# A change to a kernel

A Trainium2 kernel in raw Bass. Each change is traced through the code before it is run; then its result is given, and at the end why.

## The inputs

From the reference program:

~~~python
D_MODEL = 1024
BATCH = 1
SEQ = 1024
DEPTH = 1
HEAD_DIM = 64
D_MIX = D_MODEL
D_CONV = D_MIX // 2
D_ATTN = D_MIX - D_CONV
N_HEADS = D_ATTN // HEAD_DIM
CONV_WIDTH = 3
DILATED_BRANCHES = ((128, 1), (512, 4), (2048, 16))
BLOCK = 128
D_FF = ((-(-8 * D_MODEL // 3) + 255) // 256) * 256
D_IN = 3 * D_CONV + 3 * D_ATTN
EPS = 1e-6
N_META = 16
GRID_W = 64
Q_BLOCK = 128
A_HEADS = 8
A_HEAD_DIM = 64
A_QK_WIDTH = A_HEADS * 2 * A_HEAD_DIM
A_V_WIDTH = A_HEADS * 2 * A_HEAD_DIM
B_HEADS = 8
B_KV_HEADS = 2
B_GROUP = B_HEADS // B_KV_HEADS
B_HEAD_DIM = 128
B_Q_WIDTH = B_HEADS * B_HEAD_DIM
B_KV_WIDTH = B_KV_HEADS * B_HEAD_DIM
ROPE_THETA = 10000.0
SPLITS = (A_QK_WIDTH, A_QK_WIDTH, A_V_WIDTH, B_Q_WIDTH, B_KV_WIDTH, B_KV_WIDTH, D_MODEL, D_MODEL)
IN_WIDTH = sum(SPLITS)
N_EXPERTS = 16
EXPERT_FF = 512
CAPACITY_FACTOR = 2
_drawn_inputs = setup_inputs
def setup_inputs(seed=0):
    out = dict(first_inputs(seed))
    for name, value in second_inputs(seed + 1).items():
        if name != "x":
            out[name + "_2"] = value
    return out
def setup_inputs(seed=0):
    import zlib
    import numpy as np
    out = dict(_drawn_inputs(seed))
    spreads = {}
    factors = {'g_mix_2': 4.924,
     'lambda_q1_2': 8.0,
     'lambda_k1_2': 4.605,
     'lambda_q2_2': 4.027,
     'lambda_k2_2': 3.119,
     'g_subln_2': 8.0,
     'g_qnorm_2': 8.0,
     'g_knorm_2': 8.0,
     'g_ffn_2': 5.292}
    for name, (base, spread) in spreads.items():
        noise = np.random.default_rng([zlib.crc32(name.encode()), seed]).standard_normal(out[name].shape)
        drawn = base * np.exp(spread * noise) if base else spread * noise
        out[name] = __import__('jax').numpy.asarray(drawn.astype(out[name].dtype))
    for name, factor in factors.items():
        out[name] = (out[name] * factor).astype(out[name].dtype)
    return out
~~~

## The kernel

This version passes the check below. Parts that the changes do not touch are left out, as marked.

~~~python
from contextlib import ExitStack
import concourse.bass as bass
import numpy as np
from concourse import mybir
F32 = mybir.dt.float32
F32R = mybir.dt.float32r
U32 = mybir.dt.uint32
ALU = mybir.AluOpType
ACT = mybir.ActivationFunctionType
AX = mybir.AxisListType.X
P = 128
D = 1024
KD = D // P
T1 = 1024
META = 16
T2 = T1 + META
CH = 348
TP = 3 * CH
NT = T1 // P
BANK = 512
# ... lines 21 to 31 left out
HEADS = 8
KV = 2
GROUP = HEADS // KV
HB = 128
# ... lines 36 to 47 left out
NE = 16
# ... lines 49 to 56 left out
CREDIT = 1
# ... lines 58 to 89 left out
def build(nc, A, out):
    ctx = ExitStack()
    with ctx:
        base = [-(-nc.sbuf_base // 64) * 64]
        def at(name, shape, offset, dt=F32):
# ... lines 95 to 97 left out
        def put(name, shape, dt=F32):
            t = at(name, shape, base[0], dt)
            base[0] += -(-size(shape) // 32) * 32
            return t
        class Overlay:
            def __init__(self, start, end):
                self.at, self.end = start, end
            def put(self, name, shape, dt=F32):
                t = at(name, shape, self.at, dt)
                self.at += -(-size(shape) // 32) * 32
                assert self.at <= self.end, (name, self.at, self.end)
                return t
# ... lines 110 to 116 left out
        g_heads = put("g_heads_sb", [P, 3])
        G_Q8, G_SUBI, G_QNS = range(3)
        lams = put("lams_sb", [P, 4, HD])
        lam_sm = put("lam_small", [P, 8])
# ... lines 121 to 126 stand in the diff
        w_hi = [at(f"w_hi{j}", [P, KD, P], ring0 + (2 + j) * 4096, F32R) for j in range(2)]
        w_lo = [at(f"w_lo{j}", [P, KD, P], ring0 + (4 + j) * 4096, F32R) for j in range(2)]
        uT_at = base[0]
        put("normed", [P, KD, TP])
# ... lines 131 to 168 left out
        u2_hi = at("u2_hi", [P, KD, TP], uT_at, F32R)
        u2_lo = at("u2_lo", [P, KD, TP], uT_at + whole, F32R)
# ... lines 171 to 188 left out
        kmeta = o.put("kmeta", [P, 2 * META])
        qTa = o.put("qTa", [P, TP])
# ... lines 191 to 193 left out
        EA = [[o.put(f"EA{j}{m}", [P, T2]) for m in range(2)] for j in range(2)]
        vTa = EA[1][0]
# ... lines 196 to 203 left out
        obT = o.put("obT", [P, HEADS, TP])
        ob_end = o.at
        raw_b, sq_b, cos_b, sd_b, rs_b = (o.put(n, [P, TP]) for n in ("raw_b", "sq_b", "cos_part", "sd_b", "rs_b"))
        cos = o.put("cos_sb", [P, T2])
        sin = o.put("sin_sb", [P, T2])
        swapped = o.put("swapped", [P, T2])
        kTb = o.put("kTb", [P, T2])
        Vb = o.put("Vb", [P, NT + 1, HB])
        q_grp = o.put("q_grp", [P, GROUP, T2])
        qs = o.put("qs", [P, T2])
# ... lines 214 to 221 stand in the diff
        gate_b = at("gate_b", [P, KD, TP], ob_end)
        m_hi = at("m_hi", [P, KD, TP], ob_end, F32R)
        m_lo = at("m_lo", [P, KD, TP], yT_at, F32R)
        assert ob_end + whole <= yT_at
        uT = at("uT", [P, KD, TP], uT_at)
        xT2 = at("xT2", [P, KD, TP], uT_at + whole)
        h_row = [at(f"h_row{j}", [P, D], ring0 + j * 4096) for j in range(2)]
        u_row = [at(f"u_row{j}", [P, D], ring0 + 8192 + j * 4096) for j in range(2)]
        o = Overlay(scratch2, top)
# ... lines 231 to 233 left out
        xs = [o.put("xs_a", [P, D]), o.put("xs_b", [REST, D])]
        xsT = o.put("xsT", [P, KD, CAP])
        hidT = o.put("hidT", [P, EK, CAP])
# ... lines 237 to 243 stand in the diff
        where = o.put("where", [NE, 8 * ROUNDS], U32)
        where_f = o.put("where_f", [NE, 8 * ROUNDS])
        pick = [o.put("pick_a", [P, NE], U32), o.put("pick_b", [REST, NE], U32)]
        pick_g = [o.put("pick_g_a", [P, 1], U32), o.put("pick_g_b", [REST, 1], U32)]
        pick_s = [o.put("pick_s_a", [P, 1], U32), o.put("pick_s_b", [REST, 1], U32)]
        weight = [o.put("weight_a", [P, NE]), o.put("weight_b", [REST, NE])]
        fin = [at(f"fin{j}", [P, D], xT_at + j * 4096) for j in range(NT)]
        g_fin = at("g_fin", [P, D], uT_at)
        fin_sq = at("fin_sq", [P, D], uT_at + 4096)
        fin_s = at("fin_s", [P, 3, NT], uT_at + 8192)
        PS = ctx.enter_context(nc.psum_tensor("PS", [P, 8, BANK], F32))
        def bank(b, n=BANK, start=0, rows=P):
            return PS[0:rows, b, start:start + n]
        def banks(b, n, width):
            return PS[:, b:b + n, 0:width]
        def wide(b, n, rows=P):
            return PS[0:rows, :, :].rearrange("p b n -> p (b n)")[:, b * BANK:b * BANK + n]
# ... lines 261 to 280 left out
        S = {n: sem(n) for n in lasting}
# ... lines 282 to 284 left out
        N = {s: sem(f"norm_{s}") for s in ("sq", "acc", "ss", "sd", "r", "h")}
        bufs = [first_bufs, first_bufs, second_bufs, second_bufs]
        def norm_root(act, k, width, src, n_banks, w):
# ... lines 288 to 293 left out
            act.activation(sd[:, 0:width].rearrange("p (n w) -> p n w", w=w), banks(0, n_banks, w), ACT.Sqrt,
                           scale=1.0 / D, bias=eps[:, :]).then_inc(N["sd"], 1)
# ... lines 296 to 330 left out
        def seen(engine):
            engine.sem_inc(S["seen"], 1)
        mm = nc.tensor.matmul
        def turn(out, in_, k=P):
            return nc.tensor.transpose(out, in_, eye[0:k, 0:k])
        def project_split(pe, j, n, to, width, hi, lo, ready=None):
            pe.wait_ge(S["w_split"], n + 1)
            for c in range(KD):
                if ready is not None:
                    ready(c)
                for k, (w, src) in enumerate(((w_hi, hi), (w_hi, lo), (w_lo, hi))):
                    for b, to_bank in enumerate(to):
                        last = mm(bank(to_bank, width), w[j][:, c, :], src[:, c, b * width:(b + 1) * width], start=(c == 0 and k == 0),
                                  stop=(c == KD - 1 and k == 2))
            return last.then_inc(S["w_used"], 1)
# ... lines 346 to 387 left out
        with nc.Block() as block:
# ... lines 389 to 418 left out
            def _(act):
# ... lines 420 to 436 left out
                with act.Fori(0, DCT) as p:
# ... lines 438 to 454 left out
                    def exp(u):
# ... lines 456 to 459 left out
                        act.activation(E1[u % 4][:, 0:nk], E1[u % 4][:, 0:nk], ACT.Exp, scale=-1.0, bias=small[:, u % 4:u % 4 + 1],
                                       accum_out=small[:, 4 + u % 4:5 + u % 4]).then_inc(S["a1_e"], 1)
# ... lines 462 to 522 left out
            def _(dve):
# ... lines 524 to 542 left out
                with dve.Fori(0, DCT) as p:
# ... lines 544 to 570 left out
                    def scores(s):
                        t, kc = chunks[s]
                        k0, k1 = kc * BANK, min((kc + 1) * BANK, (t + 1) * P)
                        for a in range(2):
                            u = 2 * t + a
                            part, low = small[:, 20 + u % 4:21 + u % 4], small[:, u % 4:u % 4 + 1]
                            if a == 0:
                                dve.wait_ge(S["a1_s"], NS * p + s + 1)
                            if u >= 4 and kc == 0:
                                dve.wait_ge(S["a1_t"], NU * p + last_turn[u - 4] + 1)
                            if kc:
                                dve.wait_ge(S["a1_max"], 2 * NS * p + 2 * (s - 1) + a + 1)
                            seen(dve)
                            dve.tensor_tensor_reduce(E1[u % 4][:, k0:k1], bank(2 * (s % 2) + a, k1 - k0), bias1[:, T1 - (t + 1) * P + k0:T1 - (t + 1) * P + k1],
                                                     -1.0, part if kc else BIG, ALU.add, ALU.min, low if s == last_chunk[t] else part).then_inc(S["a1_max"], 1)
                    def result(u):
                        dve.wait_ge(S["a1_e"], 16 * p + u + 1)
                        dve.reciprocal(small[:, 16 + u % 4:17 + u % 4], small[:, 4 + u % 4:5 + u % 4]).then_inc(S["a1_rd"], 1)
                        dve.wait_ge(S["a1_rd"], 16 * p + u + 1)
                        dve.wait_ge(S["a1_o"], NU * p + last_turn[u] + 1)
                        dve.tensor_scalar(y_tok[:, u // 2, bass.ds(p * P + (u % 2) * HD, HD)], bank(7, HD), small[:, 16 + u % 4:17 + u % 4],
                                          None, ALU.mult).then_inc(S["a1_y"], 1)
# ... lines 593 to 678 left out
            def _(pe):
# ... lines 680 to 699 left out
                with pe.Fori(0, DCT) as p:
# ... lines 701 to 722 left out
                    def scores(s):
                        t, kc = chunks[s]
                        k0, k1 = kc * BANK, min((kc + 1) * BANK, (t + 1) * P)
                        if s == 0:
                            pe.wait_ge(S["a1_qn"], 2 * p + 2)
                        if s >= 2:
                            pe.wait_ge(S["a1_max"], 2 * NS * p + 2 * (s - 2) + 2)
                        for a in range(2):
                            r = slice(a * HD, (a + 1) * HD)
                            last = mm(bank(2 * (s % 2) + a, k1 - k0), qT1[r, t * P:(t + 1) * P], kT1[r, k0:k1], start=True, stop=True)
                        last.then_inc(S["a1_s"], 1)
                    def taken(step):
                        pe.wait_ge(S["a1_pt_a" if step % 2 else "a1_pt_d"], NU // 2 * p + step // 2 + 1)
                    def turn_probs(step):
                        u, kc = turns[step]
                        if kc == 0:
                            pe.wait_ge(S["a1_e"], 16 * p + u + 1)
                        if step >= 3:
                            taken(step - 3)
                        elif step == 2:
                            pe.wait_ge(S["a1_vs"], 2 * p + 1)
                        for j in range(4 * kc, min(4 * kc + 4, u // 2 + 1)):
                            last = turn(bank(4 + step % 3, P, (j % 4) * P), E1[u % 4][:, j * P:(j + 1) * P])
                        last.then_inc(S["a1_t"], 1)
                    def values(step):
                        u, kc = turns[step]
                        t, a = u // 2, u % 2
                        taken(step)
                        if step == 0:
                            pe.wait_ge(S["a1_vs"], 2 * p + 2)
                        elif kc == 0:
                            pe.wait_ge(S["a1_y"], 16 * p + u + CREDIT)
                        for j in range(4 * kc, min(4 * kc + 4, t + 1)):
                            last = mm(bank(7, HD), PT1[step % 4][:, j % 4, :], V1[:, j, a * HD:(a + 1) * HD], start=(j == 0), stop=(j == t))
                        last.then_inc(S["a1_o"], 1)
# ... lines 758 to 784 left out
                with pe.Fori(0, NF // 2) as i:
                    for j in range(2):
                        pe.wait_ge(S["up_h"], 2 * i + j - 1 + 2 * CREDIT)
                        ready = None if j else lambda c: pe.wait_ge(S["n_lo"], KD + c + 1)
# ... lines 789 to 818 left out
                norm_sum(pe, 2, 3, CH)
                project_split(pe, 0, A0, *triple(0), lambda c: pe.wait_ge(S["n_lo"], 2 * KD + c + 1))
        nc.clear_and_free_semaphores(list(first_sems.values()))
# ... lines 822 to 824 left out
        up_ld = [sem(f"up_ld{j}") for j in range(EK)]
        down_ld = sem("down_ld")
        row_st = [sem(f"row_st{j}") for j in range(4)]
# ... lines 828 to 833 stand in the diff
                    load(sp, n + 2, 0)
                    sp.wait_ge(S["w_split"], n + 3)
                    load(sp, n + 3, 0)
# ... lines 837 to 847 left out
                sp.dma_start(cos[:, :], A["cos"]).then_inc(S["rope_ld"], 16)
                sp.dma_start(sin[:, :], A["sin"]).then_inc(S["rope_ld"], 16)
                pairs(B0 + 2, GB0 + 4)
                sp.wait_ge(S["bb_ob"], HEADS * (NT + 1))
                sp.wait_ge(S["m_st"], 16)
                def merged(c):
                    sp.dma_start(mergedT[:, bass.ds(c, 1), :], m_keep[:, bass.ds(c, 1), :]).then_inc(S["m_ld"], 16)
# ... lines 855 to 857 left out
                sp.wait_ge(S["w_used"], tile_done(BR0 - 1))
                def residual_chunk(c):
                    sp.dma_start(xT2[:, bass.ds(c, 1), :], x_keep[:, bass.ds(c, 1), :]).then_inc(S["keep_ld"], 16)
# ... lines 861 to 867 stand in the diff
                def expert_rows(w, e, j):
                    return w[bass.ds(e, 1), j * P:(j + 1) * P, :].rearrange("a p n -> p (a n)")
                for j in range(EK):
# ... lines 871 to 891 left out
                sp.dma_start(g_fin[:, :], A["g_final_2"].rearrange("(a n) -> a n", a=1).broadcast_to([P, D])).then_inc(S["gfin_ld"], 16)
                sp.wait_ge(S["ex_add_a"], 16 * NE)
                sp.wait_ge(S["ex_add_b"], 16 * NE)
# ... lines 895 to 901 left out
            def _(pool):
# ... lines 903 to 937 left out
                def scatter(e):
# ... lines 939 to 941 left out
                    for r, (rows, done) in enumerate((("ex_ra", "ex_add_a"), ("ex_rb", "ex_add_b"))):
                        pool.wait_ge(S[rows], e * 2 + 2 + CREDIT)
                        seen(pool)
                        pool.indirect_dma_start(h_rows, bass.IndirectOffsetOnAxis(ap=pick_s[r][:, :], axis=0), y_row[r][:, :], None,
                                                compute_op=ALU.add).then_inc(S[done], 16)
# ... lines 947 to 956 left out
            def _(act):
                act.wait_ge(S["as_init"], 1)
                act.wait_ge(S["keep_st"], 48)
                with act.Fori(0, HEADS) as h:
                    n_head = A0 + 3 * h
                    act.wait_ge(S["w_used"], tile_done(n_head))
                    act.activation(thirds(qTa[:, :]), banks(0, 3, CH), ACT.Copy, scale=HD ** -0.5).then_inc(S["aa_qs"], 1)
                    act.wait_ge(S["aa_qs"], h + 1)
                    for k in range(2):
                        half = slice(k * HD, (k + 1) * HD)
                        act.activation(q_parts[k][half, :], qTa[half, :], ACT.Copy).then_inc(S["aa_qh"], 1)
                    act.wait_ge(S["aa_ks"], 7 * h + 1)
                    for k in range(2):
                        for n in (k, 1 - k):
# ... lines 971 to 977 stand in the diff
                    act.wait_ge(S["aa_v"], 3 * h + 3)
                    act.activation(Va[0:META, NT, :], bank(7, P, 0, META), ACT.Copy).then_inc(S["aa_vs"], 1)
                    def take_pt(t):
# ... lines 981 to 984 left out
                        act.activation(PTa[t % 2][:, 0:NT, 0:m], wide(5, NT * P).rearrange("p (j n) -> p j n", n=P)[:, :, 0:m], ACT.Copy).then_inc(S["aa_pt"], 1)
                        act.activation(PTa[t % 2][0:META, NT, 0:m], bank(7, m, 256, META), ACT.Copy).then_inc(S["aa_pt9"], 1)
                    def square(t):
                        m = P if t < NT else META
                        act.wait_ge(S["aa_y"], 9 * h + t + 1 + CREDIT)
                        act.activation(junk[0:m, :], o_tok[0:m, t, bass.ds(h * P, P)], ACT.Square,
                                       accum_out=ss2[0:m, t, bass.ds(h, 1)]).then_inc(S["aa_ssq"], 1)
                        act.wait_ge(S["aa_ssq"], 9 * h + t + 1)
                    def exp(t, k):
# ... lines 994 to 996 left out
                        act.activation(e[0:m, :], e[0:m, :], ACT.Exp, scale=-1.0, bias=small[0:m, 8 + 2 * (t % 2) + k:9 + 2 * (t % 2) + k],
                                       accum_out=small[0:m, 12 + 2 * (t % 2) + k:13 + 2 * (t % 2) + k]).then_inc(S["aa_e"], 1)
                    def result(t):
                        m = P if t < NT else META
                        act.wait_ge(S["aa_o"], 9 * h + t + 1)
                        seen(act)
                        act.activation(o_tok[0:m, t, bass.ds(h * P, P)], bank(7, P, 0, m), ACT.Copy, scale=small[0:m, 20 + t % 3:21 + t % 3]).then_inc(S["aa_y"], 1)
# ... lines 1004 to 1032 left out
                for g in range(KV):
                    v0, z0 = 3 * g, g * (GROUP + 1)
# ... lines 1035 to 1044 left out
                    def root(n):
# ... lines 1046 to 1049 left out
                        act.activation(sd_b[:, 0:T1], wide(6, T1), ACT.Sqrt, scale=1.0 / HB, bias=eps[:, :]).then_inc(S["ob_sd"], 1)
                        act.activation(sd_b[:, T1:T2], bank(3 * (n % 2) + 2, META, 384), ACT.Sqrt, scale=1.0 / HB, bias=eps[:, :]).then_inc(S["ob_sd"], 1)
# ... lines 1052 to 1054 left out
                    act.wait_ge(S["w_used"], tile_done(B0 + g * ITEMS + GROUP + 1))
                    if g == 0:
                        act.wait_ge(S["m_st"], 16)
                    act.activation(thirds(vTb[:, :]), banks(3, 3, CH), ACT.Copy).then_inc(S["ob_vf"], 1)
                    for n in range(2):
                        act.wait_ge(S["ob_v"], v0 + n + 1)
                        act.activation(Vb[:, 4 * n:4 * n + 4, :], bank(6 + n).rearrange("p (t n) -> p t n", n=P), ACT.Copy).then_inc(S["ob_vs"], 1)
                    act.wait_ge(S["ob_v"], v0 + 3)
                    act.activation(Vb[0:META, NT, :], bank(5, P, 0, META), ACT.Copy).then_inc(S["ob_vs"], 1)
                    with act.Fori(0, GROUP) as j:
                        def head(j):
                            return (g * GROUP + j) * 9
                        def take_pt(t):
                            m = P if t < NT else META
                            act.wait_ge(S["bb_t"], head(j) + t + 1)
                            if t >= 2:
                                act.wait_ge(S["bb_o"], head(j) + t - 1)
                            act.activation(PTb[t % 2][:, 0:NT, 0:m], wide(5, NT * P).rearrange("p (j n) -> p j n", n=P)[:, :, 0:m], ACT.Copy).then_inc(S["bb_pt"], 1)
                            act.activation(PTb[t % 2][0:META, NT, 0:m], bank(7, m, 256, META), ACT.Copy).then_inc(S["bb_pt9"], 1)
# ... lines 1074 to 1081 stand in the diff
                with act.Fori(0, KD // 2) as i:
                    for j in range(2):
                        act.wait_ge(S["w_used"], tile_done(GB0 + 2 * i + j))
                        seen(act)
                        act.activation(gate_b[:, bass.ds(2 * i + j, 1), :].rearrange("p a (n w) -> p (a n) w", w=CH), banks(3 * j, 3, CH), ACT.Sigmoid).then_inc(S["mg_sb"], 1)
                act.wait_ge(S["pad_set"], 4)
                for c in range(HEADS):
                    act.activation(ob_hi[:, c, :], obT[:, c, :], ACT.Copy).then_inc(S["br_hi"], 1)
                with act.Fori(0, KD) as d:
                    act.wait_ge(S["mg_tmp"], d + 1)
                    seen(act)
                    act.activation(m_hi[:, bass.ds(d, 1), :], mergedT[:, bass.ds(d, 1), :], ACT.Copy).then_inc(S["mg_hi"], 1)
# ... lines 1094 to 1096 left out
                act.activation(aff[:, :, :], aff[:, :, :], ACT.Exp).then_inc(S["lg_e"], 1)
                for t in range(NT + 1):
                    rows = P if t < NT else META
                    for buf, first, src, done, st in ((h_row, 6, "hr_t", "hr_c", 0), (u_row, 2, "ur_t", "ur_c", 2)):
                        if t >= 2:
                            act.wait_ge(row_st[st + t % 2], 16 * (t // 2))
                        for n in range(2):
                            act.wait_ge(S[src], 2 * t + n + 1)
                            act.activation(buf[t % 2][0:rows, n * BANK:(n + 1) * BANK], bank(first + n, BANK, 0, rows), ACT.Copy).then_inc(S[done], 1)
                act.sem_inc(S["ex_rb"], CREDIT)
                with act.Fori(0, NE) as e:
# ... lines 1108 to 1112 left out
                    for n in range(2):
                        act.wait_ge(S["ex_r"], e * 2 + n + 1)
                        seen(act)
                        act.activation(y_row[1][:, n * BANK:(n + 1) * BANK], bank(5 + n, BANK, 0, REST), ACT.Copy,
                                       scale=weight[1][:, bass.ds(e, 1)]).then_inc(S["ex_rb"], 1)
# ... lines 1118 to 1123 left out
            def _(dve):
# ... lines 1125 to 1131 left out
                with dve.Fori(0, HEADS) as h:
# ... lines 1133 to 1137 left out
                    dve.tensor_copy(thirds(kTa[:, :]), banks(3, 3, CH)).then_inc(S["aa_ks"], 1)
# ... lines 1139 to 1141 left out
                        dve.tensor_copy(kmeta[half, k * META:(k + 1) * META], kTa[half, T1:T2]).then_inc(S["aa_ks"], 1)
# ... lines 1143 to 1147 left out
                            dve.tensor_tensor(k_rest[k][n * HD:(n + 1) * HD, :], kTa[half, :], k_lead[k][half, :], ALU.subtract).then_inc(S["aa_ks"], 1)
# ... lines 1149 to 1159 left out
                    def scores(t, k):
                        m = P if t < NT else META
                        low = small[0:m, 8 + 2 * (t % 2) + k:9 + 2 * (t % 2) + k]
                        bias = biasH[:, T1 - P - t * P:2 * T1 - P - t * P] if t < NT else zero[0:m, :].broadcast_to([m, T1])
                        if t >= 2 and k == 0:
                            dve.wait_ge(S["aa_t"], 9 * h + t - 1)
                        if t == 1 and k == 0:
                            dve.wait_ge(S["aa_v"], 3 * h + 3)
                        if k == 0:
                            dve.tensor_copy(EA[t % 2][0][0:m, T1:T2], meta_a[0:m, t, 0, :])
                            dve.tensor_copy(EA[t % 2][1][0:m, T1:T2], meta_a[0:m, t, 1, :])
                        dve.wait_ge(S["aa_s"], 18 * h + 2 * t + k + 1)
                        seen(dve)
                        dve.tensor_tensor_reduce(EA[t % 2][k][0:m, 0:T1], wide(2 * k, T1, m), bias, -1.0, low_a[0:m, t, k:k + 1], ALU.add, ALU.min,
                                                 low).then_inc(S["aa_max"], 1)
# ... lines 1175 to 1222 left out
                for g in range(KV):
                    z0 = g * (GROUP + 1)
                    for n in range(GROUP + 1):
# ... lines 1226 to 1228 left out
                        if i:
                            dve.wait_ge(S["ob_q"], i)
                        if g and n == 0:
                            dve.wait_ge(S["bb_t"], g * GROUP * (NT + 1))
                        dve.tensor_tensor(cos_b[:, 0:T2], raw_b[:, 0:T2], cos[:, :], ALU.mult).then_inc(S["ob_m"], 1)
                        dve.wait_ge(S["ob_sd"], 2 * i + 2)
                        dve.reciprocal(rs_b[:, 0:T2], sd_b[:, 0:T2]).then_inc(S["ob_r"], 1)
                        dve.wait_ge(S["ob_sw"], i + 1)
                        for k in range(3):
                            w = min(CH, T2 - k * CH)
                            c = slice(k * CH, k * CH + w)
                            if i and k == 0:
                                dve.wait_ge(S["ob_m3"], i)
                            ins = dve.tensor_tensor(swapped[:, c], bank(3 * (n % 2) + k, w), sin[:, c], ALU.mult)
# ... lines 1243 to 1245 left out
                        dve.tensor_tensor(swapped[:, :], swapped[:, :], cos_b[:, 0:T2], ALU.add).then_inc(S["ob_m3"], 1)
                        dve.wait_ge(S["ob_m3"], i + 1)
                        dve.wait_ge(S["ob_r"], i + 1)
# ... lines 1249 to 1257 stand in the diff
                            n = tiles.stop - tiles.start
                            dve.tensor_scalar(meta_b[0:m, tiles, :].rearrange("p t n -> p (t n)"), bank(4, n * META, tiles.start * META, m), -1.0, None,
                                              ALU.mult).then_inc(S["bb_ms"], 1)
                        dve.wait_ge(S["bb_ms"], 4 * n_head + 2)
# ... lines 1262 to 1296 stand in the diff
                    dve.tensor_tensor(ob_lo[:, c, :], obT[:, c, :], ob_hi[:, c, :], ALU.subtract).then_inc(S["br_lo"], 1)
                with dve.Fori(0, KD // 2) as i:
                    for j in range(2):
                        d = 2 * i + j
                        gate, m = (t[:, bass.ds(d, 1), :].rearrange("p a (n w) -> p (a n) w", w=CH) for t in (gate_b, mergedT))
                        dve.wait_ge(S["w_used"], tile_done(BR0 + d))
                        dve.tensor_tensor(gate, gate, banks(3 * j, 3, CH), ALU.mult).then_inc(S["mg_mb"], 1)
                        dve.wait_ge(S["m_ld"], 16 * d + 16)
                        dve.wait_ge(S["mg_mb"], d + 1 + 2 * CREDIT)
                        dve.tensor_tensor(m, m, gate, ALU.add).then_inc(S["mg_tmp"], 1)
                        dve.wait_ge(S["mg_hi"], d + 1)
                        dve.tensor_tensor(m_lo[:, bass.ds(d, 1), :], mergedT[:, bass.ds(d, 1), :], m_hi[:, bass.ds(d, 1), :], ALU.subtract).then_inc(S["mg_lo"], 1)
# ... lines 1309 to 1318 left out
                dve.tensor_copy(aff[:, 0:NT, :], bank(0, NT * NE).rearrange("p (t n) -> p t n", n=NE)).then_inc(S["router_step"], 1)
                dve.tensor_copy(aff[0:META, NT, :], bank(0, NE, NT * NE, META)).then_inc(S["router_step"], 1)
# ... lines 1321 to 1349 left out
                for r, rows in enumerate((P, REST)):
                    dve.tensor_copy(pick[r][:, :], bank(0, NE, 2 * r * NE, rows)).then_inc(S["tk_c"], 1)
                    dve.tensor_copy(weight[r][:, :], bank(0, NE, (2 * r + 1) * NE, rows)).then_inc(S["tk_c"], 1)
                dve.wait_ge(S["tk_c"], 4)
                with dve.Fori(0, NE) as e:
# ... lines 1355 to 1357 left out
                    for j in range(EK):
                        dve.wait_ge(S["ex_s"], e * EK + j + 1)
                        dve.wait_ge(S["ex_u"], e * EK + j + 1)
                        dve.tensor_tensor(hidT[:, j, :], silu_e[j % 2][:, :], bank(4 + 2 * (j % 2), CAP), ALU.mult).then_inc(S["ex_h"], 1)
# ... lines 1362 to 1365 left out
                    for n in range(2):
                        dve.wait_ge(S["ex_r"], e * 2 + n + 1)
                        dve.tensor_scalar(y_row[0][:, n * BANK:(n + 1) * BANK], bank(3 + n), weight[0][:, bass.ds(e, 1)], None, ALU.mult).then_inc(S["ex_ra"], 1)
                dve.wait_ge(S["gfin_ld"], 16)
                for t in range(NT):
                    dve.wait_ge(S["fin_sd"], t + 1)
                    dve.reciprocal(fin_s[:, 2, t:t + 1], fin_s[:, 1, t:t + 1]).then_inc(S["fin_r"], 1)
                    dve.wait_ge(S["fin_r"], t + 1)
                    dve.scalar_tensor_tensor(fin[t][:, :], fin[t][:, :], fin_s[:, 2, t:t + 1], g_fin[:, :], ALU.mult, ALU.mult).then_inc(S["fin_o"], 1)
            @block.tensor
            def _(pe):
                pe.sem_inc(S["bb_s"], CREDIT)
# ... lines 1378 to 1399 stand in the diff
                            if m < P:
                                seen(pe)
                            for keys, part in ((0, k_lead), (1, k_rest)):
                                for b in range(2):
# ... lines 1404 to 1409 stand in the diff
                        if t == 0:
                            pe.wait_ge(S["aa_vs"], 3 * h + 3)
                        pe.wait_ge(S["aa_c"], 9 * h + t + 1)
                        if m < P:
                            seen(pe)
                        for j in range(NT):
                            turn(bank(5 + j // 4, m, (j % 4) * P), e[0:m, j * P:(j + 1) * P], m)
                        if t >= 1:
                            pe.wait_ge(S["aa_y"], 9 * h + t + CREDIT)
                            if m < P:
                                seen(pe)
                        turn(bank(7, m, 256, META), e[0:m, T1:T2], m).then_inc(S["aa_t"], 1)
                    def values(t):
                        m = P if t < NT else META
                        pe.wait_ge(S["aa_pt"], 9 * h + t + 1)
                        pe.wait_ge(S["aa_pt9"], 9 * h + t + 1)
# ... lines 1426 to 1432 stand in the diff
                        if t in (3, 7, 8):
                            last.then_inc(S["aa_v"], 1)
                    for t in range(NT + 1):
                        if t < NT:
                            scores(t + 1)
                        if t >= 1:
                            values(t - 1)
                        if t == NT:
                            pe.wait_ge(S["aa_max"], 18 * h + 18 + CREDIT)
                            project_split(pe, 0, n_head + 3, *triple(0))
                        turn_probs(t)
                    values(NT)
                for t in range(NT + 1):
                    m = P if t < NT else META
                    pe.wait_ge(S["as_n"], t + 1)
                    for half in range(2):
                        if t >= 2:
                            pe.wait_ge(S["as_lo"], 2 * (t - 2) + half + 1)
                        elif t:
                            pe.wait_ge(S["aa_y"], 9 * HEADS + CREDIT)
# ... lines 1453 to 1466 left out
                for g in range(KV):
                    z0 = g * (GROUP + 1)
                    def normed(n):
# ... lines 1470 to 1480 left out
                        mm(bank(first + 2, META, 384), ones[:, :], sq_b[:, T1:T2], start=True, stop=True).then_inc(S["ob_ss"], 1)
                    if g:
                        pe.wait_ge(S["bb_ob"], g * GROUP * (NT + 1))
# ... lines 1484 to 1492 left out
                    normed(GROUP)
                    pe.wait_ge(S["ob_m2"], 3 * (z0 + GROUP))
                    project_split(pe, 1, B0 + g * ITEMS + GROUP + 1, *triple(3))
                    pe.wait_ge(S["ob_vf"], g + 1)
                    pe.wait_ge(S["ob_sd"], 2 * (z0 + GROUP + 1))
                    for t in range(NT + 1):
                        m = P if t < NT else META
# ... lines 1500 to 1554 stand in the diff
                        pe.wait_ge(S["mg_sb"], 2 * i + j - 1 + 2 * CREDIT)
                        project_split(pe, j, GB0 + 2 * i + j, *triple(3 * j))
                pe.wait_ge(S["mg_sb"], KD + 2 * CREDIT)
                with pe.Fori(0, KD // 2) as i:
                    for j in range(2):
                        pe.wait_ge(S["mg_mb"], 2 * i + j - 1 + 2 * CREDIT)
                        project_split(pe, j, BR0 + 2 * i + j, (3 * j, 3 * j + 1, 3 * j + 2), CH, ob_hi, ob_lo,
# ... lines 1562 to 1569 left out
                pe.wait_ge(S["router_ld"], 16)
# ... lines 1571 to 1637 left out
def layout(inputs):
# ... lines 1639 to 1656 left out
    down = a["w_down"][0].reshape(NF // 2, 2, P, 2, HALF, P).transpose(3, 0, 2, 1, 4, 5).reshape(NF, P, KD, P)
    w_in2, w_a, w_b, w_out2 = (by_column_tile(a[n][0]) for n in ("w_in_2", "w_branch_a_2", "w_branch_b_2", "w_out_2"))
    late = [w_in2[c + h] for h in range(HEADS) for c in (QA, KA, VA)]
    late += [t for d in range(KD) for t in (w_in2[GA + d], w_a[d])]
    late += [w_in2[c] for g in range(KV) for c in (KB + g, *range(QB + g * GROUP, QB + (g + 1) * GROUP), VB + g)]
    late += [*w_in2[GB:GB + KD], *w_b, *w_out2]
# ... lines 1663 to 1670 stand in the diff
    from concourse.bass_utils import run_bass_kernel_spmd as run
    nc = bacc.Bacc("TRN2", target_bir_lowering=False, num_devices=1)
    arrays, aps = {}, {}
# ... lines 1674 to 1680 left out
~~~

## The check

Each version is built for the chip and then run in the instruction-level simulator with its race detector on. The run must end, and the outputs must be finite and agree with the reference within bounds. A version can fail by a data race, a semaphore race, a deadlock, NaN or inf, wrong values, a read of memory that it has not written, or a refusal by the build. The simulator fills memory that was never written with NaN and refuses most reads of bytes that still belong to an earlier tile.

## Change 1, to the kernel above

~~~diff
--- before.py
+++ after.py
@@ -121,6 +121,7 @@
         eps = put("eps_sb", [P, 1])
         zero = put("zero_sb", [P, 1])
         small = put("small_sb", [P, 64])
+        router = put("router_sb", [P, KD, NE])
         ring0 = base[0]
         ring = [put(f"ring{j}", [P, KD, P]) for j in range(6)]
         w_raw = ring[0:2]
@@ -214,8 +215,8 @@
         vTb = o.put("vTb", [P, TP])
         meta_b = o.put("meta_b", [P, NT + 1, META])
         low_b = o.put("low_b", [P, NT + 1])
-        o = Overlay(ob_end, ob_end + 5 * 4 * TP)
-        EB = [o.put(f"EB{j}", [P, T2]) for j in range(2)]
+        o = Overlay(ob_end, o.at)
+        EB = [o.put(f"EB{j}", [P, T2]) for j in range(3)]
         PTb = [o.put(f"PTb{j}", [P, NT + 1, P]) for j in range(2)]
         ob_hi = at("ob_hi", [P, HEADS, TP], uT_at, F32R)
         ob_lo = at("ob_lo", [P, HEADS, TP], late_at, F32R)
@@ -237,7 +238,6 @@
         silu_e = [o.put(f"silu_e{j}", [P, CAP]) for j in range(2)]
         yT = o.put("yT", [P, KD, CAP])
         y_row = [o.put("y_row_a", [P, D]), o.put("y_row_b", [REST, D])]
-        router = o.put("router_sb", [P, KD, NE])
         aff = o.put("aff", [P, NT + 1, NE])
         affT = o.put("affT", [NE, T2])
         best = o.put("best", [NE, 8 * ROUNDS])
@@ -828,6 +828,7 @@
         with nc.Block() as block:
             @block.sync
             def _(sp):
+                sp.dma_start(router[:, :, :], A["w_router_2"]).then_inc(S["router_ld"], 16)
                 with sp.Fori(0, HEADS) as h:
                     n = A0 + 3 * h
                     sp.wait_ge(S["w_split"], n + 1)
@@ -861,7 +862,6 @@
                 pairs(BR0 + 2, OUT0 + 2, residual_chunk)
                 pairs(OUT0 + 2, ALL_TILES)
                 sp.wait_ge(S["w_used"], tile_done(ALL_TILES - 1))
-                sp.dma_start(router[:, :, :], A["w_router_2"][0].rearrange("(c p) n -> p c n", p=P)).then_inc(S["router_ld"], 16)
                 wg, wu, wd = A["w_gate_2"], A["w_up_2"], A["w_down_2"][0]
                 def expert_cols(w, e, j):
                     return w[bass.ds(e, 1), j].rearrange("a p c n -> p (a c) n")
@@ -971,7 +971,7 @@
                             act.activation(k_lead[k][n * HD:(n + 1) * HD, :], kTa[k * HD:(k + 1) * HD, :], ACT.Copy).then_inc(S["aa_kh"], 1)
                     act.wait_ge(S["w_used"], tile_done(n_head + 2))
                     act.activation(thirds(vTa[:, 0:2 * CH]), banks(6, 2, CH), ACT.Copy).then_inc(S["aa_vf"], 1)
-                    act.activation(vTa[:, 2 * CH:T2], bank(0, T2 - 2 * CH), ACT.Copy).then_inc(S["aa_vf"], 1)
+                    act.activation(vTa[:, 2 * CH:T2], bank(5, T2 - 2 * CH), ACT.Copy).then_inc(S["aa_vf"], 1)
                     for n in range(2):
                         act.wait_ge(S["aa_v"], 3 * h + n + 1)
                         act.activation(Va[:, 4 * n:4 * n + 4, :], bank(5 + n).rearrange("p (t n) -> p t n", n=P), ACT.Copy).then_inc(S["aa_vs"], 1)
@@ -1074,8 +1074,8 @@
                         for t in range(NT + 1):
                             m = P if t < NT else META
                             act.wait_ge(S["bb_max"], head(j) + t + 1)
-                            act.activation(EB[t % 2][0:m, :], EB[t % 2][0:m, :], ACT.Exp, scale=-1.0, bias=small[0:m, 24 + t % 2:25 + t % 2],
-                                           accum_out=small[0:m, 26 + t % 2:27 + t % 2]).then_inc(S["bb_e"], 1)
+                            act.activation(EB[t % 3][0:m, :], EB[t % 3][0:m, :], ACT.Exp, scale=-1.0, bias=small[0:m, 24 + t % 3:25 + t % 3],
+                                           accum_out=small[0:m, 27 + t % 3:28 + t % 3]).then_inc(S["bb_e"], 1)
                             if t >= 1:
                                 take_pt(t - 1)
                         take_pt(NT)
@@ -1249,9 +1249,9 @@
                         if i == 1:
                             dve.wait_ge(S["m_st"], 16)
                         dve.tensor_tensor(dst, swapped[:, :], rs_b[:, 0:T2], ALU.mult).then_inc(S["ob_q"], 1)
-                    with dve.Fori(0, GROUP) as j:
-                        def head(j):
-                            return (g * GROUP + j) * 9
+                    def head(j):
+                        return (g * GROUP + j) * (NT + 1)
+                    def meta_scores(j):
                         n_head = g * GROUP + j
                         dve.wait_ge(S["bb_mt"], n_head + 1)
                         for m, tiles in ((P, slice(0, NT)), (META, slice(NT, NT + 1))):
@@ -1262,35 +1262,45 @@
                         for m, tiles in ((P, slice(0, NT)), (META, slice(NT, NT + 1))):
                             dve.tensor_reduce(low_b[0:m, tiles], meta_b[0:m, tiles, :], AX, ALU.min).then_inc(S["bb_ms"], 1)
                         dve.wait_ge(S["bb_ms"], 4 * n_head + 4)
-                        def scores(t):
-                            m = P if t < NT else META
-                            e = EB[t % 2]
-                            if t >= 2:
-                                dve.wait_ge(S["bb_t"], head(j) + t - 1)
-                            dve.tensor_copy(e[0:m, T1:T2], meta_b[0:m, t, :])
-                            dve.wait_ge(S["bb_s"], head(j) + t + 1 + CREDIT)
-                            seen(dve)
-                            dve.tensor_tensor_reduce(e[0:m, 0:T1], wide(2 * (t % 2), T1, m), zero[0:m, :].broadcast_to([m, T1]), -1.0, low_b[0:m, t:t + 1], ALU.add, ALU.min,
-                                                     small[0:m, 24 + t % 2:25 + t % 2]).then_inc(S["bb_max"], 1)
-                        def divide(t):
-                            m = P if t < NT else META
-                            r = small[0:m, 30 + t % 2:31 + t % 2]
-                            dve.wait_ge(S["bb_e"], head(j) + t + 1)
-                            dve.reciprocal(r, small[0:m, 26 + t % 2:27 + t % 2]).then_inc(S["bb_rd"], 1)
-                            dve.wait_ge(S["bb_rd"], head(j) + t + 1)
-                            dve.tensor_scalar(EB[t % 2][0:m, :], EB[t % 2][0:m, :], r, None, ALU.mult).then_inc(S["bb_p"], 1)
-                        def result(t):
-                            m = P if t < NT else META
-                            dve.wait_ge(S["bb_o"], head(j) + t + 1)
-                            dve.tensor_copy(obT[:, bass.ds(g * GROUP + j, 1), t * P:t * P + m].rearrange("p a n -> p (a n)"), bank(7, m)).then_inc(S["bb_ob"], 1)
-                        scores(0)
+                    def scores(j, t):
+                        m = P if t < NT else META
+                        e = EB[t % 3]
+                        if t >= 3:
+                            dve.wait_ge(S["bb_t"], head(j) + t - 2)
+                        dve.tensor_copy(e[0:m, T1:T2], meta_b[0:m, t, :])
+                        dve.wait_ge(S["bb_s"], head(j) + t + 1 + CREDIT)
+                        seen(dve)
+                        dve.tensor_tensor_reduce(e[0:m, 0:T1], wide(2 * (t % 2), T1, m), zero[0:m, :].broadcast_to([m, T1]), -1.0, low_b[0:m, t:t + 1], ALU.add, ALU.min,
+                                                 small[0:m, 24 + t % 3:25 + t % 3]).then_inc(S["bb_max"], 1)
+                    def divide(j, t):
+                        m = P if t < NT else META
+                        r = small[0:m, 30 + t % 3:31 + t % 3]
+                        dve.wait_ge(S["bb_e"], head(j) + t + 1)
+                        dve.reciprocal(r, small[0:m, 27 + t % 3:28 + t % 3]).then_inc(S["bb_rd"], 1)
+                        dve.wait_ge(S["bb_rd"], head(j) + t + 1)
+                        dve.tensor_scalar(EB[t % 3][0:m, :], EB[t % 3][0:m, :], r, None, ALU.mult).then_inc(S["bb_p"], 1)
+                    def result(j, t):
+                        m = P if t < NT else META
+                        dve.wait_ge(S["bb_o"], head(j) + t + 1)
+                        dve.tensor_copy(obT[:, bass.ds(g * GROUP + j, 1), t * P:t * P + m].rearrange("p a n -> p (a n)"), bank(7, m)).then_inc(S["bb_ob"], 1)
+                    def attend(j, more):
                         for t in range(NT + 1):
                             if t < NT:
-                                scores(t + 1)
-                            divide(t)
+                                scores(j, t + 1)
+                            elif more:
+                                meta_scores(j + 1)
+                            divide(j, t)
                             if t >= 1:
-                                result(t - 1)
-                        result(NT)
+                                result(j, t - 1)
+                        if more:
+                            dve.wait_ge(S["bb_t"], head(j) + NT - 1)
+                            scores(j + 1, 0)
+                        result(j, NT)
+                    meta_scores(0)
+                    scores(0, 0)
+                    with dve.Fori(0, GROUP - 1) as j:
+                        attend(j, True)
+                    attend(GROUP - 1, False)
                 dve.memset(obT[:, :, T2:TP], 0.0).then_inc(S["pad_set"], 1)
                 for c in range(HEADS):
                     dve.wait_ge(S["br_hi"], c + 1)
@@ -1378,22 +1388,13 @@
                 with pe.Fori(0, HEADS) as h:
                     n_head = A0 + 3 * h
                     project_split(pe, 1, n_head + 1, *triple(3))
-                    pe.wait_ge(S["aa_y"], 9 * h + CREDIT)
-                    pe.wait_ge(S["aa_qs"], h + 1)
-                    project_split(pe, 0, n_head + 2, (6, 7, 0), CH, u2_hi, u2_lo)
-                    pe.wait_ge(S["aa_ks"], 7 * h + 3)
-                    for t in range(NT + 1):
-                        m = P if t < NT else META
-                        if m < P:
-                            seen(pe)
-                        last = mm(bank(4, 2 * META, t * 2 * META, m), qTa[:, t * P:t * P + m], kmeta[:, :], start=True, stop=True)
-                    last.then_inc(S["aa_mt"], 1)
                     def scores(t):
                         m = P if t < NT else META
                         if t == 0:
                             pe.wait_ge(S["aa_ks"], 7 * h + 7)
                             pe.wait_ge(S["aa_ql"], 2 * h + 2)
-                            pe.wait_ge(S["aa_vf"], 2 * h + 2)
+                            pe.wait_ge(S["aa_kh"], 4 * h + 4)
+                            pe.wait_ge(S["aa_qs"], h + 1)
                         for k in range(2):
                             if t:
                                 pe.wait_ge(S["aa_max"], 18 * h + 2 * t + k - 1 + CREDIT)
@@ -1404,6 +1405,19 @@
                                     last = mm(bank(2 * k + b, BANK, 0, m), q_parts[k][:, t * P:t * P + m], part[k][:, b * BANK:(b + 1) * BANK],
                                               start=(keys == 0), stop=(keys == 1))
                             last.then_inc(S["aa_s"], 1)
+                    def ready(c):
+                        if c == KD - 2:
+                            pe.wait_ge(S["aa_ks"], 7 * h + 3)
+                            for t in range(NT + 1):
+                                m = P if t < NT else META
+                                if m < P:
+                                    seen(pe)
+                                last = mm(bank(4, 2 * META, t * 2 * META, m), qTa[:, t * P:t * P + m], kmeta[:, :], start=True, stop=True)
+                            last.then_inc(S["aa_mt"], 1)
+                            scores(0)
+                    pe.wait_ge(S["aa_y"], 9 * h + CREDIT)
+                    pe.wait_ge(S["aa_ks"], 7 * h + 1)
+                    project_split(pe, 0, n_head + 2, (6, 7, 5), CH, u2_hi, u2_lo, ready)
                     def turn_probs(t):
                         m = P if t < NT else META
                         e = EA[t % 2][0]
@@ -1426,7 +1440,7 @@
                         for j in range(NT):
                             mm(bank(7, P, 0, m), PTa[t % 2][:, j, 0:m], Va[:, j, :], start=(j == 0), stop=False)
                         mm(bank(7, P, 0, m), PTa[t % 2][0:META, NT, 0:m], Va[0:META, NT, :], start=False, stop=True).then_inc(S["aa_o"], 1)
-                    scores(0)
+                    pe.wait_ge(S["aa_vf"], 2 * h + 2)
                     for t in range(NT + 1):
                         m = P if t < NT else META
                         last = turn(bank(5 + t // 4, P, (t % 4) * P, m), vTa[:, t * P:t * P + m])
@@ -1500,55 +1514,67 @@
                         last = turn(bank(6 + t // 4 if t < NT else 5, P, (t % 4) * P, m), vTb[:, t * P:t * P + m])
                         if t in (3, 7, 8):
                             last.then_inc(S["ob_v"], 1)
-                    with pe.Fori(0, GROUP) as j:
-                        def head(j):
-                            return (g * GROUP + j) * 9
-                        pe.wait_ge(S["ob_vs"], 3 * g + 3)
+                    def head(j):
+                        return (g * GROUP + j) * (NT + 1)
+                    def meta_scores(j):
                         pe.wait_ge(S["bb_qs"], g * GROUP + j + 1)
-                        pe.wait_ge(S["ob_q"], z0 + GROUP + 1)
                         for t in range(NT + 1):
                             m = P if t < NT else META
                             if m < P:
                                 seen(pe)
                             last = mm(bank(4, META, t * META, m), qs[:, t * P:t * P + m], kTb[:, T1:T2], start=True, stop=True)
                         last.then_inc(S["bb_mt"], 1)
-                        def scores(t):
-                            m = P if t < NT else META
-                            if t >= 2:
-                                pe.wait_ge(S["bb_max"], head(j) + t - 1)
+                    def scores(j, t):
+                        m = P if t < NT else META
+                        if t >= 2:
+                            pe.wait_ge(S["bb_max"], head(j) + t - 1)
+                        if m < P:
+                            seen(pe)
+                        for b in range(2):
+                            last = mm(bank(2 * (t % 2) + b, BANK, 0, m), qs[:, t * P:t * P + m], kTb[:, b * BANK:(b + 1) * BANK], start=True, stop=True)
+                        last.then_inc(S["bb_s"], 1)
+                    def turn_probs(j, t):
+                        m = P if t < NT else META
+                        e = EB[t % 3]
+                        pe.wait_ge(S["bb_p"], head(j) + t + 1)
+                        if m < P:
+                            seen(pe)
+                        for i in range(NT):
+                            turn(bank(5 + i // 4, m, (i % 4) * P), e[0:m, i * P:(i + 1) * P], m)
+                        if t >= 1:
+                            pe.wait_ge(S["bb_ob"], head(j) + t)
                             if m < P:
                                 seen(pe)
-                            for b in range(2):
-                                last = mm(bank(2 * (t % 2) + b, BANK, 0, m), qs[:, t * P:t * P + m], kTb[:, b * BANK:(b + 1) * BANK], start=True, stop=True)
-                            last.then_inc(S["bb_s"], 1)
-                        def turn_probs(t):
-                            m = P if t < NT else META
-                            pe.wait_ge(S["bb_p"], head(j) + t + 1)
-                            if m < P:
-                                seen(pe)
-                            for i in range(NT):
-                                turn(bank(5 + i // 4, m, (i % 4) * P), EB[t % 2][0:m, i * P:(i + 1) * P], m)
-                            if t >= 1:
-                                pe.wait_ge(S["bb_ob"], head(j) + t)
-                                if m < P:
-                                    seen(pe)
-                            turn(bank(7, m, 256, META), EB[t % 2][0:m, T1:T2], m).then_inc(S["bb_t"], 1)
-                        def values(t):
-                            m = P if t < NT else META
-                            pe.wait_ge(S["bb_pt"], head(j) + t + 1)
-                            pe.wait_ge(S["bb_pt9"], head(j) + t + 1)
-                            for i in range(NT):
-                                mm(bank(7, m), Vb[:, i, :], PTb[t % 2][:, i, 0:m], start=(i == 0), stop=False)
-                            mm(bank(7, m), Vb[0:META, NT, :], PTb[t % 2][0:META, NT, 0:m], start=False, stop=True).then_inc(S["bb_o"], 1)
-                        scores(0)
-                        scores(1)
+                        turn(bank(7, m, 256, META), e[0:m, T1:T2], m).then_inc(S["bb_t"], 1)
+                    def values(j, t):
+                        m = P if t < NT else META
+                        pe.wait_ge(S["bb_pt"], head(j) + t + 1)
+                        pe.wait_ge(S["bb_pt9"], head(j) + t + 1)
+                        for i in range(NT):
+                            mm(bank(7, m), Vb[:, i, :], PTb[t % 2][:, i, 0:m], start=(i == 0), stop=False)
+                        mm(bank(7, m), Vb[0:META, NT, :], PTb[t % 2][0:META, NT, 0:m], start=False, stop=True).then_inc(S["bb_o"], 1)
+                    def attend(j, more):
                         for t in range(NT + 1):
                             if t + 2 <= NT:
-                                scores(t + 2)
+                                scores(j, t + 2)
                             if t >= 1:
-                                values(t - 1)
-                            turn_probs(t)
-                        values(NT)
+                                values(j, t - 1)
+                            if t == NT and more:
+                                meta_scores(j + 1)
+                                pe.wait_ge(S["bb_max"], head(j) + NT + 1)
+                                scores(j + 1, 0)
+                            turn_probs(j, t)
+                        if more:
+                            scores(j + 1, 1)
+                        values(j, NT)
+                    pe.wait_ge(S["ob_vs"], 3 * g + 3)
+                    pe.wait_ge(S["ob_q"], z0 + GROUP + 1)
+                    meta_scores(0)
+                    scores(0, 0)
+                    scores(0, 1)
+                    with pe.Fori(0, GROUP - 1) as j:
+                        attend(j, True)
+                    attend(GROUP - 1, False)
                 pe.wait_ge(S["bb_ob"], HEADS * (NT + 1))
                 with pe.Fori(0, KD // 2) as i:
                     for j in range(2):
@@ -1663,8 +1689,9 @@
     out["stream"] = np.concatenate([np.stack(tiles), down, np.stack(late)])
     for n in ("w_gate_2", "w_up_2"):
         out[n] = by_column_tile(a[n][0])
-    for n in ("x", "meta_tokens_2", "lambda_q1_2", "lambda_k1_2", "lambda_q2_2", "lambda_k2_2", "w_router_2", "w_down_2", "g_final_2"):
+    for n in ("x", "meta_tokens_2", "lambda_q1_2", "lambda_k1_2", "lambda_q2_2", "lambda_k2_2", "w_down_2", "g_final_2"):
         out[n] = a[n]
+    out["w_router_2"] = a["w_router_2"][0].reshape(KD, P, NE).transpose(1, 0, 2)
     return {n: np.ascontiguousarray(v) for n, v in (out | host_constants()).items()}
 def kernel(**inputs):
     import concourse.bacc as bacc
~~~

### Trace

1. Hunks in order.
 - `router` becomes a lasting `put` of 8·16·4 = 512 bytes. It moves before `ring0` and leaves the late overlay.
 - The attention-B overlay gets limit `o.at` and three `EB` tiles, with two `PTb` after them.
 - The router DMA moves to the start of the sync block, with a host layout `[P, KD, NE]`.
 - The third chunk of V in branch A goes from bank 0 to bank 5.
 - B's exp uses `t % 3`, with `small` columns 24-26, 27-29 and 30-32.
 - DVE and PE of branch B are pipelined across heads: `meta_scores(j + 1)`, `scores(j + 1, 0)` and `scores(j + 1, 1)` run at the tail of head j, and the last head is peeled.
 - PE of branch A runs meta scores and `scores(0)` inside the V projection at c = 6.

2. Router. The host array is `reshape(KD, P, NE).transpose(1, 0, 2)`, which is [128, 8, 16] and matches `router[:, :, :]`. It holds the same index mapping as the old "(c p) n -> p c n". One increment of 16 meets the PE wait on `router_ld` of 16. The bytes are no longer an overlay, so the early load overwrites no listed tile. The growth is small, and the full total cannot be formed.

3. Branch A banks. The K tile fills banks 3, 4 and 5. V now writes 6, 7 and 5, after `aa_ks` reaches 7h+1, the copy of K out of its banks. V's chunk in bank 5 is read by ACT with `bank(5, ...)`. V transposes then overwrite bank 5 after `pe.wait_ge(S["aa_vf"], 2 * h + 2)`. Scores use banks 0-3 after `aa_qs` and `aa_ks` 7h+7, so Q and K have left them. The inner groups use banks 0-4, while the open V accumulation uses 5-7. The Trainium skill's PSUM page says the start flag clears bits only in its own bank and quadrants, so the open sums survive.

4. Is qTa ordered before the meta matmuls? The old `aa_qs` wait stood before them. Now `ready(6)` waits only for `aa_ks` 7h+3, reads `qTa`, and waits for `aa_qs` later inside `scores(0)`. ACT writes `qTa` with `aa_qs`. The order would have to come through DVE: if DVE forms the low part of q (which `aa_ql` counts) before it copies kTa, `aa_ks` implies the write. DVE lines 1133-1137 are left out, so this remains a possible race, not a shown one. `aa_kh` 4h+4 replaces what `aa_vf` used to imply for k_lead.

5. Can `scores(0)` inside the projection deadlock? It needs `aa_ks` 7h+7, `aa_ql` and `aa_kh`. ACT's k_lead copies come before its wait on `tile_done(n_head + 2)`, so the printed ACT side does not need the unfinished V tile. DVE's score for t = 1, which overwrites vTa through EA[1][0], waits for `aa_v` 3h+3.

6. Branch B, first trips and tail of one head, with H = head(j).
 - PE issues scores 0 and 1, then at t = 0 scores 2 after `bb_max` H+1.
 - At t = 8, PE does values(7), then the meta scores of j+1, then waits for `bb_max` H+9. DVE issued scores(8) in its t = 7 trip, so this is met.
 - DVE at t = 8 waits for `bb_mt` of j+1, which PE issues without needing divide(8). Then divide(8) gives `bb_p` H+9, result(7) gives `bb_ob` H+8, and PE turns tile 8.
 - No cycle shows. The writer of qs behind `bb_qs` is left out.

7. Slots of EB. Tile 0 of j+1 reuses EB[0], last held by tile 6, and `bb_t` H+7 is waited for. Tile 1 uses EB[1] after result(8), whose `bb_o` H+9 follows the turn of tile 7. Tile 2 uses EB[2] later still. Columns of `small`: three lows 24-26, three sums 27-29 and three reciprocals 30-32, with no collision among themselves.

8. Bank 7 at the head change. `turn_probs(j + 1, 0)` waits for `bb_p` H+10, posted by a DVE instruction issued after result(j, 8). DVE is strict FIFO, and result(j, 8) is issued before the next divide, that of tile 0 of head j + 1. Banks 5 and 6 were copied by take_pt(8), which values(8) waits for. Scores(j+1, 1) reuses banks 2-3, whose reader of tile 7 is covered by `bb_max` H+9.

9. Bytes of the new overlay. T2 = 1040, so each EB takes 4160 bytes, and three take 12480. Each PTb takes 9·128·4 = 4608, so the end is 12480 + 9216 = 21696 past `ob_end`. The earlier tiles raw_b, sq_b, cos_part, sd_b and rs_b take 4·1044 = 4176 each, padded to 4192, so five take 20960. `cos_sb` starts there. Its first 21696 − 20960 = 736 bytes lie under PTb1. The old pair ended at 17536, and its limit of 20880 guarded this. The new limit `o.at` is the end of low_b, far beyond, so the assert accepts the overlap.

10. Does anything write those bytes? PTb1 starts at 17088, and cos begins 3872 bytes into it, which is element 968: block j = 7, column 72. ACT's `PTb[t % 2][:, 0:NT, 0:m]` at t = 1 writes block 7 in full on all 128 partitions. So cos[:, 0:56] is replaced by probabilities. Block 8 on 16 partitions replaces cos[0:16, 56:184].

11. Is cos still needed? The DVE loop is `for g in range(KV)`. After group 0's four heads, group 1 executes `dve.tensor_tensor(cos_b[:, 0:T2], raw_b[:, 0:T2], cos[:, :], ALU.mult)` for K and four Q heads. The printed load of cos stands once, before `pairs(B0 + 2, GB0 + 4)`, and no printed line reloads it. Thus positions 0-55 of group 1 use leftover probabilities for cosines, in both keys and queries. The norm gains are multiplied by 8, so the attention is sharp and the error is not washed out.

12. Is that overlap a race instead? Before group 1, DVE's result(8) waited for `bb_o`, PE's values waited for `bb_pt`, and so ACT's writes precede the read. In group 0 every cos read by DVE precedes `ob_q`, which PE waits for before its scores. The overwrite is ordered, and the numbers are finite.

13. Ranking. The overwritten cosine table is certain on every schedule and gives finite wrong outputs from heads 4-7 of branch B. The qTa order in step 4 would be met earlier if the left-out DVE lines do not carry it, but that is only possible. The forecast is wrong values.

Verdict before the run: it gives wrong values (chance of passing: 4 in 100).

### Result

The version read memory that it had not written, or went out of bounds.

~~~text
RuntimeError: Attempt to read data for sbuf tensor cos_sb_151 (id: 108) accessed memory that's potentially conflicting with
  - PTb1_165 (line 95, 
~~~

## Trying a fix

Steps 9 to 11 found it: `PTb1_165`, ending 21696 bytes past `ob_end`, claims the first 736 bytes of `cos_sb_151`, which starts at 20960 and is read again in group 1. The simulator refuses that read instead of returning probabilities. The message is cut after "line 95".

~~~diff
--- before.py
+++ after.py
@@ -216,6 +216,6 @@
         meta_b = o.put("meta_b", [P, NT + 1, META])
         low_b = o.put("low_b", [P, NT + 1])
-        o = Overlay(ob_end, o.at)
-        EB = [o.put(f"EB{j}", [P, T2]) for j in range(3)]
+        o = Overlay(ob_end, ob_end + 5 * 4 * TP)
+        EB = [o.put(f"EB{j}", [P, T2]) for j in range(2)] + [swapped]
         PTb = [o.put(f"PTb{j}", [P, NT + 1, P]) for j in range(2)]
         ob_hi = at("ob_hi", [P, HEADS, TP], uT_at, F32R)
~~~

The overlay ends at 17536 again, below its restored limit of 20880. `swapped` has EB's shape; PE's `ob_q` wait before `bb_mt` orders its last rotary read before EB use, and `bb_t` orders its reuse in group 1. `gate_b` waits for `bb_ob`. No space is added. The risks are a left-out user of `swapped`, the unproved `qTa` order of step 4, and left-out writers of `qs`. Chance of passing: 82 in 100.

The patched version passed the check.

The run confirms that the byte conflict is gone and that no second fault shows under the check; the patched version was not run on a chip. The patch cures the fault and keeps all three slots and the head pipelining. It gives up only `swapped` as separate scratch during the heads. The forecast leaves three points open: a left-out user of `swapped`, the `qTa` order and the writers of `qs`. All three rest on left-out lines, and no run tested them alone.

## Why change 1 failed

The deciding rule comes from the check's own text: the simulator "refuses most reads of bytes that still belong to an earlier tile". The limit `ob_end + 5 * 4 * TP` protected the table before the change, because the assert in `Overlay.put` stopped any tile from reaching it; `Overlay(ob_end, o.at)` made that assert blind.

A chip would be harmed too (not run). `take_pt(1)` overwrites `cos[:, 0:56]`, and no printed line reloads `cos` before group 1 multiplies by it.

The trace in hindsight. Steps 9 to 11 reached the real overlap. Step 12 holds as far as it goes: the accesses are ordered, and the leftover probabilities are finite. It asked only "Is that overlap a race instead?", and not whether the simulator would allow the read. Step 13 went wrong: it forecast finite wrong outputs from a read that the check refuses.

It was assumed that the read would execute. Step 10 had just shown `PTb1` holding bytes of `cos`, which is what the check's text makes the simulator refuse. The refusal comes before any comparison of outputs.

Step 4's possible `qTa` race stands unchanged in the patched version, which passed. The race detector did not reject it there, but the printed lines alone do not prove the order.

To carry over. When a change grows or moves tiles that share bytes with others, sum the bytes against every tile that is read later without being written again. Where a new tile has written such bytes, this simulator refuses most reads of them through the older tile before any wrong value is compared. An overlap is harmless where the older tile is no longer read, or is written again before it is read, with the accesses ordered.
